# A change to a kernel

A Trainium2 kernel in raw Bass. Each change is traced through the code before it is run; then its result is given, and at the end why.

## The inputs

From the reference program:

~~~python
D_MODEL = 1024
BATCH = 1
SEQ = 256
DEPTH = 2
GRID_W = 64
CTX_LEN = 256
D_MIX = D_MODEL
GROUP_W = D_MIX // 4
GLA_HEADS = 4
GLA_DV = GROUP_W // GLA_HEADS
GLA_DK = GLA_DV // 2
GLA_QK_W = GLA_HEADS * GLA_DK
GLA_GATE_RANK = 16
GLA_GATE_NORM = 16.0
GLA_CHUNK = 64
CONF_WIDTH = 31
SC_WIDTH = 3
POOL_WINDOWS = (2, 4, 8, 16)
POOL_GROUPS = 4
POOL_GW = GROUP_W // POOL_GROUPS
N_GROUPS = 4
EXPERTS_PER_GROUP = 8
N_EXPERTS = N_GROUPS * EXPERTS_PER_GROUP
TOP_K_INNER = 2
D_EXPERT = D_MODEL // 2
MOE_BLOCK = 256
NORM_EPS = 1e-6
IN_SPLITS = (GLA_QK_W, GLA_QK_W, GROUP_W, GROUP_W, GLA_GATE_RANK, GLA_GATE_RANK,
             2 * GROUP_W, GROUP_W, GROUP_W, GROUP_W, GROUP_W)
N_IN = 2 * GLA_QK_W + 2 * GLA_GATE_RANK + 8 * GROUP_W
kernel_name = 'hybrid_parallel_group_flow_block'
_drawn_inputs = setup_inputs
def setup_inputs(seed: int = 0) -> dict:
    key = jax.random.key(seed)
    keys = iter(jax.random.split(key, 32))
    def rnd(shape, scale):
        return jax.random.normal(next(keys), shape, jnp.float32) * scale
    L, D = DEPTH, D_MODEL
    return {
        'x': rnd((BATCH, SEQ, D), 1.0),
        'c': rnd((BATCH, D), 1.0),
        'ctx': rnd((BATCH, CTX_LEN, D), 1.0),
        'c_ctx': rnd((D,), 1.0),
        'w_mod': rnd((L, D, 6 * D), 0.5 * D ** -0.5),
        'b_mod': rnd((L, 6 * D), 0.02),
        'g_norm1': 1.0 + rnd((L, D), 0.05),
        'g_norm2': 1.0 + rnd((L, D), 0.05),
        'w_in': rnd((L, D, N_IN), D ** -0.5),
        'gla_w_gate_f': rnd((L, GLA_GATE_RANK, GLA_QK_W), GLA_GATE_RANK ** -0.5),
        'gla_b_gate_f': rnd((L, GLA_QK_W), 0.1),
        'gla_w_gate_b': rnd((L, GLA_GATE_RANK, GLA_QK_W), GLA_GATE_RANK ** -0.5),
        'gla_b_gate_b': rnd((L, GLA_QK_W), 0.1),
        'gla_g_out': 1.0 + rnd((L, GROUP_W), 0.05),
        'conf_w_dw': rnd((L, CONF_WIDTH, GROUP_W), CONF_WIDTH ** -0.5),
        'conf_b_dw': rnd((L, GROUP_W), 0.02),
        'conf_ln_g': 1.0 + rnd((L, GROUP_W), 0.05),
        'conf_ln_b': rnd((L, GROUP_W), 0.02),
        'sc_w_dw': rnd((L, SC_WIDTH, GROUP_W), SC_WIDTH ** -0.5),
        'pool_w': rnd((L, POOL_GROUPS, POOL_GW, POOL_GW), POOL_GW ** -0.5),
        'pool_scale': 1.0 + rnd((L, GROUP_W), 0.1),
        'w_out': rnd((L, D_MIX, D), D_MIX ** -0.5),
        'router_w_group': rnd((L, D, N_GROUPS), D ** -0.5),
        'router_b_group': rnd((L, N_GROUPS), 0.01),
        'router_w_expert': rnd((L, D, N_EXPERTS), D ** -0.5),
        'router_b_expert': rnd((L, N_EXPERTS), 0.01),
        'expert_w_in': rnd((L, N_EXPERTS, D, 2 * D_EXPERT), D ** -0.5),
        'expert_w_out': rnd((L, N_EXPERTS, D_EXPERT, D), D_EXPERT ** -0.5),
        'g_final': 1.0 + rnd((D,), 0.05),
    }
def setup_inputs(seed=0):
    import zlib
    import numpy as np
    out = dict(_drawn_inputs(seed))
    spreads = {}
    factors = {'c_ctx': 2.983,
     'gla_w_gate_f': 2.752,
     'gla_b_gate_f': 5.475,
     'gla_w_gate_b': 3.403,
     'gla_b_gate_b': 8.0,
     'gla_g_out': 5.184,
     'conf_b_dw': 5.134,
     'conf_ln_g': 5.796,
     'conf_ln_b': 21.34,
     'router_b_group': 14.404,
     'router_b_expert': 21.91,
     'pool_scale': 3.177}
    for name, (base, spread) in spreads.items():
        noise = np.random.default_rng([zlib.crc32(name.encode()), seed]).standard_normal(out[name].shape)
        drawn = base * np.exp(spread * noise) if base else spread * noise
        out[name] = jnp.asarray(drawn.astype(out[name].dtype))
    for name, factor in factors.items():
        out[name] = (out[name] * factor).astype(out[name].dtype)
    return out
~~~

## The kernel

This version passes the check below. Parts that the changes do not touch are left out, as marked.

~~~python
import numpy as np
from contextlib import ExitStack
import concourse.bass as bass
from concourse import mybir
ALU = mybir.AluOpType
ACT = mybir.ActivationFunctionType
F32 = mybir.dt.float32
BF16 = mybir.dt.bfloat16
I32 = mybir.dt.int32
U32 = mybir.dt.uint32
AX_X = mybir.AxisListType.X
P = 128
D = 1024
KT = D // P
DEPTH = 2
# ... lines 16 to 18 left out
TILES = (SEQ + CTX) // P
GRID_W = 64
ROWS = SEQ // GRID_W
# ... lines 22 to 26 left out
RANK = 16
# ... lines 28 to 34 left out
NG = 4
EPG = 8
NE = NG * EPG
# ... lines 38 to 41 left out
AHEAD = BUFS - 1
BLK = 64
HALF = D // 2
# ... lines 45 to 50 left out
PADW = 8
PX = GRID_W + 2 * PADW
POOL_X = ROWS * PX
# ... lines 54 to 57 left out
def _const_layout():
    at = 0
# ... lines 60 to 93 left out
        nt = layer_tiles(l)
# ... lines 95 to 113 left out
def psum_jobs(l):
    nt = layer_tiles(l)
    jobs = [(("mod", 0), "A"), (("mod", 1), "A"), (("modT", 0), "D"), (("mod", 2), "A"), (("mod", 3), "A"),
            (("modT", 1), "D"), (("vec",), "D")]
    jobs += [(("norm", 0, k), "AD"[k % 2]) for k in range(KT)]
    jobs += [(("cgate", 0), "A"), (("ca", 0), "D"), (("cgate", 1), "A"), (("ca", 1), "D")]
# ... lines 120 to 136 stand in the diff
            jobs += [(("ty", t - 1), "A")]
    jobs += [(("ty", nt - 1), "A")]
# ... lines 139 to 147 stand in the diff
        self.keys = [k for k, _ in jobs]
        self.readers = [c for _, c in jobs]
        self.at = {k: i for i, k in enumerate(self.keys)}
# ... lines 151 to 173 left out
def build(nc, t_in, out):
    ctx = ExitStack()
    with ctx:
# ... lines 177 to 183 left out
        gates = sb("gates", [P, 2, D])
# ... lines 185 to 187 left out
        zT = sb("zT", [P, TILES * P])
# ... lines 189 to 196 left out
        wrt = sb("wrt", [P, KT, NE + NG])
        rbias = sb("rbias", [P, 1])
# ... lines 199 to 201 left out
        msb = sb("msb", [P, 2, 512])
# ... lines 203 to 215 left out
        hd = nc.dram_tensor("h_rows", [2 * TILES * P, HALF], F32, kind="Internal").ap()
        gd = nc.dram_tensor("gate_rows", [2 * 2 * DEPTH, D], F32, kind="Internal").ap()
        yd = nc.dram_tensor("y_rows", [2 * 2 * TILES * P, HALF], F32, kind="Internal").ap()
# ... lines 219 to 224 left out
        def bc(ap, axis, n):
            v = ap.unsqueeze(axis)
            shape = list(v.shape)
            shape[axis] = n
            return v.broadcast_to(shape)
        ident = const("ident")
        ones = const("ones")
        slot = [ring[:, s * SLOT:(s + 1) * SLOT] for s in range(6)]
        aT = actT[:, :].rearrange("p (k t) -> p k t", k=KT)
# ... lines 234 to 237 left out
        sg = conv[:, 0:1024].rearrange("p (m t) -> p m t", m=2)
        glu = conv[:, 1024:2048].rearrange("p (m t) -> p m t", m=2)
# ... lines 240 to 255 left out
        htok = states[:, 0:4096].rearrange("p (t d) -> p t d", t=TILES)
        oneh = work[:, 4096:6144].bitcast(BF16).rearrange("p (n s) -> p n s", s=512)
        iota = work[:, 2048:2560]
# ... lines 259 to 270 left out
        yin = states[:, 0:4096].rearrange("p (b j d) -> p b j d", b=2, j=2)
# ... lines 272 to 290 left out
        pos = sm(2 * TILES).rearrange("p (j t) -> p j t", j=2)
        cnt = sm(9)
# ... lines 293 to 296 left out
        lgT = work[:, 3328:3840]
        made, read_a, read_d = sem("made"), sem("read_a"), sem("read_d")
# ... lines 299 to 303 left out
        s_mpar = sem("modulation_params_loaded")
        s_par = sem("params_loaded")
        s_gs = sem("gate_rows_stored")
        s_gb = sem("gates_loaded")
        s_dve, s_act, s_pool = sem("vector_step"), sem("scalar_step"), sem("pool_step")
        s_setup = sem("pool_zeroed")
# ... lines 310 to 317 left out
        s_u = sem("conf_u_ready")
        s_sq = sem("conf_squared")
# ... lines 320 to 328 left out
        s_hd = sem("h_rows_stored")
        s_M = sem("choices_ready")
        s_oneh = sem("positions_onehot")
# ... lines 332 to 340 left out
        x_idx, x_gath, x_t1, x_xeT, x_g1, x_raw, x_t2, x_sil, x_hT, x_g2, x_y, x_scat = [
            [sem(f"x_{n}{l}") for l in range(DEPTH)] for n in x_names]
        s_w1 = sem("first_output_weighted")
        s_yin = [sem("y_loaded0"), sem("y_loaded1")]
# ... lines 345 to 350 left out
        jobs = PsumJobs([j for l in range(DEPTH) for j in psum_jobs(l)])
        chunks = Ring()
        for l in range(DEPTH):
            for n, key in enumerate(stream(l)):
                chunks.add(key, n % 4)
# ... lines 356 to 362 stand in the diff
            eng.wait_ge(made, i + 1)
            return PS[i % 8]
        def done(ins, who, l, *key):
            i = jobs.at[(l,) + key]
            jobs.taken[who].append(i)
            assert jobs.taken[who] == sorted(jobs.taken[who]) and jobs.upto[i][who] == len(jobs.taken[who]), key
            return ins.then_inc(read_a if who == "A" else read_d, 1)
        def got(eng, who, l, *key):
            eng.wait_ge(read_a if who == "A" else read_d, jobs.upto[jobs.at[(l,) + key]][who])
# ... lines 372 to 380 left out
        def yin_loads(l, t):
            b = t % 2
            return sum((LAYER_T[q] - b + 1) // 2 for q in range(l)) + t // 2 + 1
# ... lines 384 to 390 stand in the diff
        WIN = [(C_CONF, C_SC), (C_SC, C_XP), (C_XP, N_IN), (C_Q, C_G), (C_G, C_CONF)]
        ewin = t_in["expert_w_in"].rearrange("l e (p h k) n -> (l e) h p (k n)", h=2, k=4)
# ... lines 393 to 406 left out
        def route(dve, link, tt, ts, stt, shift_scale, l, nt):
            N = nt * P
# ... lines 409 to 411 left out
            bank = take(dve, l, "routerT")
# ... lines 413 to 422 stand in the diff
            rev4, rev32 = bc(const("rev4"), 1, nt), bc(const("rev32"), 1, nt)
# ... lines 424 to 441 left out
                    link(stt(lm, oh, -4.0 * BIG, lm, ALU.mult, ALU.add))
# ... lines 443 to 449 stand in the diff
                tt(rhs[j][:, 0:nt, NE:], oh, bc(hi[:, j, :], 2, NE), ALU.mult)
            bank = take(dve, l, "pos")
# ... lines 452 to 456 left out
            red(pos[:, 0, 0:nt], t1, ALU.add)
            link(red(pos[:, 1, 0:nt], t2, ALU.add))
# ... lines 459 to 466 stand in the diff
            done(ins, "D", l, "cnt")
            got(dve, "D", l, "cnt")
            red(cnt[0:NE, 8:9], cnt[0:NE, 1:8], ALU.add).then_inc(s_nb, 1)
# ... lines 470 to 491 left out
            dve.memset(stab[:, :, NE:], 2000000)
# ... lines 493 to 498 stand in the diff
        def _(sp):
            sp.dma_start(craw[:, 0, :], t_in["c"][0].rearrange("(p k) -> p k", k=KT)).then_inc(s_c, 16)
            sp.dma_start(craw[:, 1, :], t_in["c_ctx"].rearrange("(p k) -> p k", k=KT)).then_inc(s_c, 16)
            for l in range(DEPTH):
                for local, key in enumerate(stream(l)):
                    s, _ = chunks.where[key]
                    n = key[2]
                    if local >= 2:
                        sp.wait_ge(slot_ready[chunks.where[stream(l)[local - 2]][0]],
# ... lines 508 to 514 stand in the diff
                        sp.wait_ge(expert_free, NE * l - (s < 3))
                    if key[1] == "mod":
                        src = wmod[l][:, :, n * 512:(n + 1) * 512]
                    elif key[1] == "win":
                        src = win[l][:, :, WIN[n][0]:WIN[n][1]]
                    else:
                        src = wout[l][:, 4 * (1 - n):4 * (1 - n) + 4, :]
                    sp.dma_start(slot_view(key), src).then_inc(slot_ready[s], 16)
                for e in range(2):
                    for c in range(3):
                        s = 3 * e + c
                        if s < 4:
                            key = [k for k in stream(l) if chunks.where[k][0] == s][-1]
                            sp.wait_ge(made, jobs.at[last_use(key)] + 1)
                        else:
                            sp.wait_ge(made, jobs.at[(l, "out", LAYER_T[l] - 1, 1)] + 1)
                        src = ewout[NE * l + e] if c == 2 else ewin[NE * l + e, c]
                        sp.dma_start(slot[s], src).then_inc(slot_ready[s], 16)
                with sp.Fori(1, NE // 2) as pair:
                    e0 = pair * 2
                    for par in range(2):
                        sp.wait_ge(expert_free, e0 + (NE * l + par - 1))
                        sp.sem_inc(s_paced, 1)
                        for c in range(3):
# ... lines 539 to 545 left out
                            if c == 2:
                                src = ewout[bass.ds(e0 + (NE * l + par), 1), :, :].rearrange("o p n -> (o p) n")
                            else:
                                src = ewin[bass.ds(e0 + (NE * l + par), 1), c, :, :].rearrange("o p n -> (o p) n")
                            sp.dma_start(slot[3 * par + c], src).then_inc(slot_ready[3 * par + c], 16)
            for t in range(XT_TILES):
                sp.wait_ge(s_fin, t + 1)
                sp.dma_start(out[0, t * P:(t + 1) * P, :], X[:, t, :]).then_inc(s_out, 16)
            sp.wait_ge(s_out, 16 * XT_TILES)
        @block.gpsimd
        def _(pool):
# ... lines 557 to 561 left out
            pool.memset(csil[:, :, :], 0.0).then_inc(s_setup, 1)
            pool.memset(poolw[:, :, :], 0.0).then_inc(s_setup, 1)
            pool.memset(wgate[:, :], 0.0).then_inc(s_setup, 1)
            pool.memset(zT[:, :], 1.0).then_inc(s_setup, 1)
            for b in range(BUFS):
                pool.dma_start(spare[:, b:b + 1], t_in["c"][0, P * b:P * (b + 1)].rearrange("(p o) -> p o", o=1)) \
                    .then_inc(m_scat[b], 16)
# ... lines 569 to 584 stand in the diff
                pool.memset(S0, 0.0).then_inc(s_setup, 1)
                n = POOL_N if nt == TILES else POOL_X
                for m in range(2):
                    got(pool, "A", l, "pool", m)
                    a, b, src = pA, pB, pin[:, m, :]
# ... lines 590 to 595 left out
                    for q in range(2 if nt == TILES else 1):
                        for h, s in ((0, a), (1, b)):
# ... lines 598 to 601 left out
                                return z[ph, 0:POOL_X].rearrange("p (r w) -> p r w", r=ROWS)[:, :, PADW:PADW + GRID_W]
# ... lines 603 to 609 stand in the diff
                            pool.wait_ge(made, jobs.at[(l, "score", t - 1, d)] + 1)
                        got(pool, "A", l, "tq", d)
# ... lines 612 to 628 stand in the diff
                def gather(buf, e, value):
# ... lines 630 to 636 left out
                def gather_x(b, k, e):
                    at = (b + 1) * (NE + AHEAD) + e
                    pool.tensor_copy(gidx_x[:, :], row_g[:, bass.ds(at, 1)]).then_inc(x_idx[l], 1)
                    pool.tensor_copy(sidx_x[:, :], row_s[:, bass.ds(at, 1)]).then_inc(x_idx[l], 1)
# ... lines 641 to 655 left out
                row_g = gtab[:, :, :].rearrange("p b e -> p (b e)")
# ... lines 657 to 662 stand in the diff
                        pool.wait_ge(m_t1, e0 + (m0 + i + 1))
# ... lines 664 to 683 left out
                    pool.wait_ge(m_scat[i], 16 * ((NE // BUFS) * (l + 1) + 1))
# ... lines 685 to 694 stand in the diff
            def link(ins):
# ... lines 696 to 698 left out
            def copy(o, i, func=ACT.Copy, **kw):
                return act.activation(o, i, func, **kw)
            def load_params(l):
                n = 0
                def ld(o, i):
                    nonlocal n
                    act.dma_start(o, i).then_inc(s_par, 16)
                    n += 1
                b = t_in["b_mod"][l].rearrange("(i p k) -> p i k", p=P, k=KT)
                act.dma_start(bmod[:, :, :], b).then_inc(s_mpar, 16)
                for i in range(2):
                    src = t_in[f"g_norm{i + 1}"][l].rearrange("(p k) -> p k", k=KT)
                    act.dma_start(gnorm[:, i, :], src).then_inc(s_mpar, 16)
                row = lambda name: t_in[name][l:l + 1, :]
                ld(vecs[0:CONF_K, :], t_in["conf_w_dw"][l])
                ld(vecs[V_CB:V_CB + 1, :], row("conf_b_dw"))
                ld(vecs[V_LG:V_LG + 1, :], row("conf_ln_g"))
                ld(vecs[V_LB:V_LB + 1, :], row("conf_ln_b"))
                ld(vecs[V_SC:V_SC + SC_K, :], t_in["sc_w_dw"][l])
                ld(vecs[V_PS:V_PS + 1, :], row("pool_scale"))
                ld(wgate[0:RANK, 0:QK_W], t_in["gla_w_gate_f"][l])
                ld(wgate[RANK:2 * RANK, QK_W:2 * QK_W], t_in["gla_w_gate_b"][l])
                ld(wgate[2 * RANK:2 * RANK + 1, 0:QK_W], row("gla_b_gate_f"))
                ld(wgate[2 * RANK:2 * RANK + 1, QK_W:2 * QK_W], row("gla_b_gate_b"))
                ld(gout[:, :], row("gla_g_out").broadcast_to([P, GROUP_W]))
                for g in range(4):
                    h = 64 * (g % 2)
# ... lines 726 to 742 stand in the diff
                elif l and t < LAYER_T[l - 1]:
                    act.wait_ge(s_comb, sum(LAYER_T[:l - 1]) + t + 1)
                link(act.activation(xn[:, t, :], X[:, t, :], ACT.Square, accum_out=ss[:, t:t + 1]))
# ... lines 746 to 754 stand in the diff
                        root_of_squares(l, n, t)
                    if t >= 1 and l < DEPTH:
# ... lines 757 to 765 stand in the diff
                    for v in range(2 if tiles == TILES else 1):
                        ins = act.activation(aT[:, k, 256 * v:256 * v + 256], bank[:, 256 * v:256 * v + 256],
# ... lines 768 to 770 left out
            for l in range(DEPTH):
                nt = LAYER_T[l]
# ... lines 773 to 784 stand in the diff
                    bank = take(act, l, "cgate", m)
                    done(copy(sg[:, m, 0:N], bank[:, 0:N], ACT.Sigmoid), "A", l, "cgate", m)
# ... lines 787 to 792 left out
                act.wait_ge(s_setup, 4 + 2 * (l + 1))
                for m in range(2):
# ... lines 795 to 797 left out
                    if nt == TILES:
# ... lines 799 to 805 stand in the diff
                    ins = copy(o, bank[:, :].rearrange("p (t d c) -> p t d c", t=2, d=2), ACT.Abs)
                    done(ins, "A", l, "zw", i)
                got(act, "A", l, "zw", 1)
# ... lines 809 to 819 stand in the diff
                    bank = take(act, l, "cum", i)
# ... lines 821 to 847 left out
                for t in range(nt):
# ... lines 849 to 853 left out
                    if t >= 2:
                        act.wait_ge(s_y, sum(LAYER_T[:l]) + t - 1)
# ... lines 856 to 858 left out
                    copy(so, so, ACT.Sqrt, bias=const("eps"), scale=1.0 / DV).then_inc(s_ro, 1)
# ... lines 860 to 863 left out
# ... lines 864 to 886 stand in the diff
                    act.wait_ge(made_sem, value)
                    copy(r, bank[:, :]).then_inc(up, 1)
                def silu(bank, s, made_sem, value, up):
                    act.wait_ge(made_sem, value)
                    copy(s, bank[:, :].rearrange("p (k n) -> p k n", k=4)[:, :, 0:BLK], ACT.Silu).then_inc(up, 1)
# ... lines 892 to 908 left out
        def _(pe):
            mm = pe.matmul
            tr = pe.transpose
            freed = {"A": 0, "D": 0}
            def open_(l, *key):
                i = jobs.at[(l,) + key]
                assert i == jobs.next, (key, jobs.keys[jobs.next])
                jobs.next += 1
                if i >= 8:
                    for c in jobs.readers[i - 8]:
                        if jobs.upto[i - 8][c] > freed[c]:
                            freed[c] = jobs.upto[i - 8][c]
                            pe.wait_ge(read_a if c == "A" else read_d, freed[c])
                return PS[i % 8]
# ... lines 923 to 934 left out
            def mod_T(l, i):
                got(pe, "A", l, "mod", 2 * i + 1)
                bank = open_(l, "modT", i)
                for h in range(2):
                    rows = msb[:, h, :].rearrange("p (q k) -> p k q", k=KT)
                    for k in range(KT):
                        ins = mm(bank[64 * h:64 * h + 64, 2 * k:2 * k + 2], rows[:, k, :], const("sel"),
                                 start=True, stop=True)
                ins.then_inc(made, 1)
# ... lines 944 to 951 left out
            for l in range(DEPTH):
                nt = LAYER_T[l]
                N = nt * P
# ... lines 955 to 969 left out
                def channels(w, m, *key):
# ... lines 971 to 974 left out
                    return ins.then_inc(made, 1)
# ... lines 976 to 987 left out
# ... lines 988 to 994 stand in the diff
                    bank = open_(l, "zw", i)
                    for t in range(2):
                        a = (2 * i + t) * P
# ... lines 998 to 1014 stand in the diff
                    ins = mm(bank[:, 0:N], ones, sg[:, m, 0:N], start=m == 0, stop=m == 1)
                ins.then_inc(made, 1)
                got(pe, "D", l, "zw", 1)
                for i, name in enumerate(("cum_f", "after", "cum_b", "prev")):
                    bank = open_(l, "cum", i)
                    mm(bank[:, :], const(name), la[:, i // 2, :, :].rearrange("p t c -> p (t c)"), start=True,
                       stop=True).then_inc(made, 1)
# ... lines 1022 to 1026 left out
                ins.then_inc(made, 1)
                w = chunk(l, "win", 3)
                for t in range(TILES):
# ... lines 1030 to 1038 left out
                    for m in range(2):
                        bank = open_(l, "pm", m)
                        rows = pin[:, m, 0:POOL_X].rearrange("p (r w) -> p r w", r=ROWS)[:, :, PADW:PADW + GRID_W]
# ... lines 1042 to 1048 left out
                for d in range(2):
# ... lines 1050 to 1052 left out
                    for name, j in (("tq", 0), ("tk", 1)):
# ... lines 1054 to 1056 left out
                        ins.then_inc(made, 1)
                for t in (2, 3, 0, 1):
                    for par in range(2):
# ... lines 1060 to 1064 left out
                        ins.then_inc(made, 1)
                got(pe, "A", l, "tk", 1)
                n_y = sum(LAYER_T[:l])
                def rows_T(t):
                    pe.wait_ge(s_y, n_y + t + 1)
                    bank = open_(l, "ty", t)
# ... lines 1071 to 1082 stand in the diff
                        pe.wait_ge(s_S, l + 1)
                    bank = open_(l, "o", t)
# ... lines 1085 to 1095 left out
                    ins.then_inc(made, 1)
# ... lines 1097 to 1104 left out
                for t in range(nt):
                    got(pe, "A", l, "ty", t)
                    for h in range(2):
# ... lines 1108 to 1112 left out
                        ins.then_inc(made, 1)
                norm_T(l, 1, nt)
                got(pe, "A", l, "norm", 1, KT - 2)
# ... lines 1116 to 1122 stand in the diff
                for t in range(nt):
                    ins = tr(bank[:, t * (NE + NG):(t + 1) * (NE + NG)], lgT[0:NE + NG, t * P:(t + 1) * P],
                             ident[0:NE + NG, 0:NE + NG])
                ins.then_inc(made, 1)
                for t in range(nt):
                    for h in range(2):
                        bank = open_(l, "htok", t, h)
                        for k in range(4):
                            ins = tr(bank[:, k * P:(k + 1) * P], aT[:, 4 * h + k, t * P:(t + 1) * P], ident)
# ... lines 1132 to 1138 stand in the diff
                for t in range(nt):
# ... lines 1140 to 1142 left out
                ins.then_inc(made, 1)
                bank = open_(l, "cnt")
# ... lines 1145 to 1164 stand in the diff
                got(pe, "D", l, "extra")
# ... lines 1166 to 1231 left out
        def _(dve):
# ... lines 1233 to 1242 left out
            def invert_rms(l, n, t):
                dve.wait_ge(s_ss, norm_base(l, n) + t + 1)
                dve.reciprocal(rstd[:, t:t + 1], rstd[:, t:t + 1]).then_inc(s_rstd, 1)
            def combine(l, t):
                dve.wait_ge(s_w1, sum(LAYER_T[:l]) + t + 1)
                if t == 0:
                    dve.wait_ge(s_gb, 16 * GATE_LOADS[l, 5])
                y1, y2 = yin[:, t % 2, 0, :], yin[:, t % 2, 1, :]
                link(stt(y1, y2, wt[:, 1, t:t + 1], y1, ALU.mult, ALU.add))
                link(tt(y1, y1, gates[:, t // XT_TILES, :], ALU.mult))
                tt(X[:, t, :], X[:, t, :], y1, ALU.add).then_inc(s_comb, 1)
            def shift_scale(l, i):
                n, what = (0, i) if i < 2 else (1, i - 3)
                bank = take(dve, l, "modT", i)
                m = bank[:, 0:2 * KT].rearrange("p (k v) -> p v k", v=2)
                b = bc(bmod[:, i, :], 1, 2)
                if i in (2, 5):
                    done(tt(gvec[:, i // 5, :, :], m, b, ALU.add), "D", l, "modT", i)
                    return
                if what == 0:
                    done(tt(modv[:, n, 0, :, :], m, b, ALU.add), "D", l, "modT", i)
                else:
                    ins = tt(mt, m, b, ALU.add)
                    done(ins, "D", l, "modT", i)
                    got(dve, "D", l, "modT", i)
                    stt(modv[:, n, 1, :, :], mt, 1.0, bc(gnorm[:, n, :], 1, 2), ALU.add,
                        ALU.mult).then_inc(s_modv, 1)
# ... lines 1270 to 1315 left out
            for l in range(DEPTH):
                nt = LAYER_T[l]
# ... lines 1318 to 1337 stand in the diff
                    bank = take(dve, l, "ca", m)
# ... lines 1339 to 1346 left out
                dve.sem_inc(s_u, 1)
# ... lines 1348 to 1404 left out
                def masked(t):
                    for d in range(2):
                        bank = take(dve, l, "score", t, d)
                        mask = bc(const("cum_b" if d else "cum_f"), 1, HEADS)
                        ins = tt(scm[:, d, :].rearrange("p (h i) -> p h i", h=HEADS),
                                 bank[:, :].rearrange("p (h i) -> p h i", h=HEADS), mask, ALU.mult)
                        done(ins, "D", l, "score", t, d)
                masked(0)
                for n in range(1, NCH):
                    for d in range(2):
                        c, p = ORDER[d][n], ORDER[d][n - 1]
                        v = step(stt(S[:, d, c, :], S[:, d, p, :], dec[:, d, c:c + 1], S[:, d, c, :], ALU.mult, ALU.add))
# ... lines 1417 to 1431 stand in the diff
                    dve.tensor_reduce(so, sq, AX_X, ALU.add).then_inc(s_so, 1)
# ... lines 1433 to 1441 left out
                dve.wait_ge(s_gb, 16 * GATE_LOADS[l, 2])
# ... lines 1443 to 1517 left out
~~~

## The check

Each version is built for the chip and then run in the instruction-level simulator with its race detector on. The run must end, and the outputs must be finite and agree with the reference within bounds. A version can fail by a data race, a semaphore race, a deadlock, NaN or inf, wrong values, a read of memory that it has not written, or a refusal by the build. The simulator fills memory that was never written with NaN and refuses most reads of bytes that still belong to an earlier tile.

## Change 1, to the kernel above

~~~diff
--- before.py
+++ after.py
@@ -120,17 +120,19 @@
     jobs += [(("scb", 0), "A"), (("scb", 1), "A"), (("scc", 0), "A"), (("scc", 1), "A")]
     jobs += [(("scx", 0), "D"), (("scx", 1), "D"), (("pool", 0), "A"), (("pool", 1), "A")]
     jobs += [(("z",), "A")]
-    jobs += [(("zw", 0), "AD"), (("zw", 1), "AD")]
+    jobs += [(("zw", 0), "AD"), (("zw", 1), "AD"), (("mean",), "D")]
     jobs += [(("g", t), "A") for t in range(nt)]
-    jobs += [(("mean",), "D"), (("var",), "A")]
+    jobs += [(("var",), "A")]
     jobs += [(("cum", i), "A") for i in range(4)] + [(("dec",), "A")]
     jobs += [(("qkv", 0), "A"), (("pm", 0), "D"), (("pm", 1), "D")]
     jobs += [(("qkv", t), "A") for t in range(1, TILES)]
     jobs += [(("mod", 4), "A"), (("mod", 5), "A")]
     jobs += [(("tq", 0), "A"), (("tk", 0), "A"), (("modT", 2), "D"), (("tq", 1), "A"), (("tk", 1), "A")]
     jobs += [(("kv", t, par), "D") for t in (2, 3, 0, 1) for par in range(2)]
+    jobs += [(("score", 0, 0), "D"), (("score", 0, 1), "D")]
     for t in range(nt):
-        jobs += [(("score", t, 0), "D"), (("score", t, 1), "D")]
+        if t + 1 < nt:
+            jobs += [(("score", t + 1, 0), "D"), (("score", t + 1, 1), "D")]
         jobs += [(k, "A" if k[0] == "mod" else "D") for k in fillers(l).get(t, [])]
         jobs += [(("o", t), "AD")]
         if t:
@@ -139,9 +141,9 @@
     jobs += [(("out", t, h), "D") for t in range(nt) for h in range(2)]
     jobs += [(("norm", 1, k), "AD"[k % 2]) for k in range(KT)]
     jobs += [(("router",), "A"), (("routerT",), "D")]
-    jobs += [(("htok", t, h), "AD"[h]) for t in range(nt) for h in range(2)]
-    jobs += [(("mod", 10), "A"), (("mod", 11), "A"), (("modT", 5), "D")]
-    jobs += [(("pos",), "D"), (("cnt",), "D"), (("slots",), "D"), (("extra",), "D")]
+    jobs += [(("htok", t, h), "A") for t in range(nt) for h in range(2)]
+    jobs += [(("mod", 10), "A"), (("mod", 11), "A")]
+    jobs += [(("pos",), "D"), (("cnt",), "D"), (("slots",), "D"), (("extra",), "D"), (("modT", 5), "D")]
     return [((l,) + k, c) for k, c in jobs]
 class PsumJobs:
     def __init__(self, jobs):
@@ -356,7 +358,7 @@
             for e in range(NE):
                 for c in range(3):
                     chunks.add((l, "expert", e, c), 3 * (e % 2) + c)
-        N_PAR = 19
+        N_PAR = 21
         LAYER_T = [layer_tiles(l) for l in range(DEPTH)]
         def take(eng, l, *key):
             i = jobs.at[(l,) + key]
@@ -384,7 +386,7 @@
         GATE_LOADS = {}
         for l in range(DEPTH):
             for i in (2, 5):
-                GATE_LOADS[l, i] = max(GATE_LOADS.values(), default=0) + (2 if l < DEPTH - 1 else 1)
+                GATE_LOADS[l, i] = len(GATE_LOADS) + 1
         wmod = [t_in["w_mod"][l].rearrange("(p k) n -> p k n", k=KT) for l in range(DEPTH)]
         win = [t_in["w_in"][l].rearrange("(p k) n -> p k n", k=KT) for l in range(DEPTH)]
         wout = [t_in["w_out"][l].rearrange("(k p) n -> p k n", p=P) for l in range(DEPTH)]
@@ -413,10 +415,6 @@
             ins = dve.tensor_copy(big_t(logit), bank[:, 0:nt * (NE + NG)].rearrange("p (t n) -> p t n", t=nt))
             done(ins, "D", l, "routerT")
             got(dve, "D", l, "routerT")
-            for t in range(nt):
-                bank = take(dve, l, "htok", t, 1)
-                ins = dve.tensor_copy(htok[:, t, HALF:D], bank[:, :])
-                done(ins, "D", l, "htok", t, 1)
             lg, le = big_t(logit)[:, :, NE:], big_t(logit)[:, :, 0:NE]
             gm, cm, dv, e2, den, pg, v1, v2 = [small_t(z) for z in rr]
             d4, e4, c4, o4 = [big_t(z) for z in r4]
@@ -443,7 +441,6 @@
             tt(M, oh1, oh2, ALU.add).then_inc(s_M, 1)
             ins = tt(dv, v2, v1, ALU.subtract)
             ins.then_inc(s_ddh, 1)
-            shift_scale(l, 5)
             hi = const(f"hi{l}").rearrange("p (j t) -> p j t", j=2)
             for j, oh in enumerate((oh1, oh2)):
                 ts(rhs[j][:, 0:nt, 0:NE], oh, const("tok1"), None, ALU.mult)
@@ -459,8 +456,8 @@
             dve.wait_ge(s_iota, l + 1)
             for j in range(2):
                 for t in range(nt):
-                    ins = ts(oneh[:, j * nt + t, 0:N], iota[:, 0:N], pos[:, j, t:t + 1], None, ALU.is_equal)
-            ins.then_inc(s_oneh, 1)
+                    ts(oneh[:, j * nt + t, 0:N], iota[:, 0:N], pos[:, j, t:t + 1], None,
+                       ALU.is_equal).then_inc(s_oneh, 1)
             bank = take(dve, l, "cnt")
             link(dve.tensor_copy(cnt[0:NE, 0:1], bank[0:NE, 0:1]))
             ins = ts(cnt[0:NE, 1:8], const("thr", NE)[:, 0:7], bank[0:NE, 0:1], None, ALU.is_lt)
@@ -493,6 +490,7 @@
             bank = take(dve, l, "extra")
             ins = dve.tensor_copy(xtab[0:1, :], bank[0:1, 0:2 * NE])
             done(ins, "D", l, "extra")
+            shift_scale(l, 5)
         GATHERS = [len(range(b, NE + AHEAD, BUFS)) for b in range(BUFS)]
         block = ctx.enter_context(nc.Block())
         @block.sync
@@ -508,7 +506,7 @@
                                    chunks.where[stream(l)[local - 2]][1])
                     if l and local == 4:
                         for b in range(2):
-                            sp.wait_ge(s_yin[b], 32 * yin_loads(l - 1, LAYER_T[l - 1] - 2 + b))
+                            sp.wait_ge(s_yin[b], 16 * yin_loads(l - 1, LAYER_T[l - 1] - 2 + b))
                     if local >= 4:
                         sp.wait_ge(made, jobs.at[last_use(stream(l)[local - 4])] + 1)
                     elif l:
@@ -569,16 +567,17 @@
             for l in range(DEPTH):
                 nt = LAYER_T[l]
                 vs = 2 if l < DEPTH - 1 else 1
-                def load_gates(i):
+                def store_gates(i):
                     g = i // 5
                     got(pool, "D", l, "modT", i)
                     row = 2 * (2 * l + g)
                     pool.dma_start(gd[row:row + 2, :].rearrange("v (p k) -> p v k", k=KT),
                                    gvec[:, g, :, :]).then_inc(s_gs, 16)
+                def load_gates(i):
+                    g = i // 5
                     pool.wait_ge(s_gs, 16 * (2 * l + g + 1))
-                    for v in range(vs):
-                        pool.dma_start(gates[:, v, :], gd[row + v:row + v + 1, :].broadcast_to([P, D])) \
-                            .then_inc(s_gb, 16)
+                    row = 2 * (2 * l + g)
+                    pool.dma_start(gates[:, 0:vs, :], bc(gd[row:row + vs, :], 0, P)).then_inc(s_gb, 16)
                 if l:
                     pool.wait_ge(s_comb, sum(LAYER_T[:l]))
                 pool.memset(pin[:, :, :], 0.0).then_inc(s_setup, 1)
@@ -603,7 +602,6 @@
                             link(pool.tensor_tensor(mid(s), mid(s), mid(inv), ALU.mult))
                             link(pool.tensor_tensor(mid(src), mid(s), mid(src), ALU.subtract))
                     pool.sem_inc(s_pdiff, 1)
-                load_gates(2)
                 for t in range(nt):
                     for d in range(2):
                         if t:
@@ -612,17 +610,20 @@
                         pool.tensor_tensor(qbd[:, d, :].rearrange("p (h i) -> p h i", h=HEADS),
                                            bc(qdT[:, d, t * P:(t + 1) * P], 1, HEADS), bc(const("heads"), 2, P),
                                            ALU.mult).then_inc(s_qbd, 1)
+                    if t == 0:
+                        store_gates(2)
+                load_gates(2)
                 pool.wait_ge(made, jobs.at[(l, "router")] + 1)
                 pool.iota(iota, pattern=[[1, 512]], base=0, channel_multiplier=0,
                           allow_small_or_imprecise_dtypes=True).then_inc(s_iota, 1)
                 pool.wait_ge(s_res, sum(LAYER_T[:l + 1]))
-                load_gates(5)
-                got(pool, "D", l, "extra")
+                pool.wait_ge(made, jobs.at[(l, "slots")] + 1)
                 pool.memset(xg[:, :, :], 0.0).then_inc(s_pool, 1)
                 pool.memset(xg_x, 0.0).then_inc(s_pool, 1)
                 steps[0] += 2
                 pool.wait_ge(s_pool, steps[0])
-                pool.wait_ge(s_hd, 16 * sum(LAYER_T[:l + 1]))
+                got(pool, "D", l, "extra")
+                pool.wait_ge(s_hd, 16 * (l + 1))
                 rows_h = hd[0:2 * nt * P, :]
                 rows_y = yd[0:4 * nt * P, :]
                 m0 = (NE + 1) * l
@@ -657,6 +658,8 @@
                 row_s = stab[:, :, :].rearrange("p b e -> p (b e)")
                 for e in range(AHEAD):
                     gather(e, e, (NE + AHEAD) * l + e + 1)
+                store_gates(5)
+                load_gates(5)
                 with pool.Fori(0, NE // BUFS) as turn:
                     e0 = turn * BUFS
                     for i in range(BUFS):
@@ -685,10 +688,8 @@
                 for t in range(nt):
                     if t >= 2:
                         pool.wait_ge(s_comb, sum(LAYER_T[:l]) + t - 1)
-                    for j in range(2):
-                        a = 2 * P * (j * nt + t)
-                        src = yd[a:a + 2 * P, :].rearrange("(p h) n -> p (h n)", h=2)
-                        pool.dma_start(yin[:, t % 2, j, :], src).then_inc(s_yin[t % 2], 16)
+                    src = yd[0:4 * nt * P, :].rearrange("(j t p h) n -> t p j (h n)", j=2, t=nt, h=2)[t]
+                    pool.dma_start(yin[:, t % 2, :, :], src).then_inc(s_yin[t % 2], 16)
         @block.scalar
         def _(act):
             steps = [0]
@@ -726,17 +727,22 @@
                     ld(poolw[h:h + 64, g // 2, h:h + 64], t_in["pool_w"][l, g])
                 ld(wre[:, :, :], t_in["router_w_expert"][l].rearrange("(p k) n -> p k n", k=KT))
                 ld(wrg[:, :, :], t_in["router_w_group"][l].rearrange("(p k) n -> p k n", k=KT))
-                ld(rbias[0:NE, :], t_in["router_b_expert"][l:l + 1, :].rearrange("o n -> n o"))
-                ld(rbias[NE:NE + NG, :], t_in["router_b_group"][l:l + 1, :].rearrange("o n -> n o"))
+                for g in (0, 64):
+                    ld(rbias[g:g + NE, :], t_in["router_b_expert"][l:l + 1, :].rearrange("o n -> n o"))
+                    ld(rbias[g + NE:g + NE + NG, :], t_in["router_b_group"][l:l + 1, :].rearrange("o n -> n o"))
                 assert n == N_PAR, n
             act.dma_start(cst[:, :], t_in["consts"]).then_inc(s_cst, 16)
             act.dma_start(X[:, 0:XT_TILES, :], t_in["x"][0].rearrange("(t p) d -> p t d", p=P)).then_inc(s_in, 16)
             act.dma_start(X[:, XT_TILES:, :], t_in["ctx"][0].rearrange("(t p) d -> p t d", p=P)).then_inc(s_in, 16)
-            act.wait_ge(s_setup, 4)
-            load_params(0)
+            act.wait_ge(s_setup, 1)
             act.wait_ge(s_c, 32)
             for v in range(2):
                 act.activation(csil[:, :, v], craw[:, v, :], ACT.Silu).then_inc(s_csil, 1)
+            act.wait_ge(s_setup, 4)
+            load_params(0)
+            def mod_rows(l, n):
+                bank = take(act, l, "mod", n)
+                done(copy(msb[:, n % 2, :], bank[:, :]), "A", l, "mod", n)
             def root_of_squares(l, n, t):
                 if n == 1:
                     act.wait_ge(s_res, sum(LAYER_T[:l]) + t + 1)
@@ -746,9 +752,12 @@
                 copy(rstd[:, t:t + 1], ss[:, t:t + 1], ACT.Sqrt, bias=const("eps"), scale=1.0 / D).then_inc(s_ss, 1)
             def norm(l, n, tiles):
                 outputs = LAYER_T[l - 1] if l and n == 0 else 0
+                if outputs and l < DEPTH:
+                    mod_rows(l, 0)
+                    mod_rows(l, 1)
                 for t in range(-1 if outputs else 0, tiles + 1):
                     if t + 1 < outputs:
-                        act.wait_ge(s_yin[(t + 1) % 2], 32 * yin_loads(l - 1, t + 1))
+                        act.wait_ge(s_yin[(t + 1) % 2], 16 * yin_loads(l - 1, t + 1))
                         y1 = yin[:, (t + 1) % 2, 0, :]
                         copy(y1, y1, scale=wt[:, 0, t + 1:t + 2]).then_inc(s_w1, 1)
                     if 0 <= t < tiles:
@@ -757,9 +766,9 @@
                         act.wait_ge(s_rstd, norm_base(l, n) + t)
                         act.activation(xn[:, t - 1, :], X[:, t - 1, :], ACT.Copy,
                                        scale=rstd[:, t - 1:t]).then_inc(s_xn, 1)
-            def mod_rows(l, n):
-                bank = take(act, l, "mod", n)
-                done(copy(msb[:, n % 2, :], bank[:, :]), "A", l, "mod", n)
+                    if outputs and l < DEPTH and t == 1:
+                        mod_rows(l, 2)
+                        mod_rows(l, 3)
             def modulate(l, n, tiles):
                 for k in range(0, KT, 2):
                     bank = take(act, l, "norm", n, k)
@@ -773,12 +782,13 @@
                 N = nt * P
                 vs = 2 if l < DEPTH - 1 else 1
                 n_y = sum(LAYER_T[:l])
-                for n in range(4):
-                    mod_rows(l, n)
                 if l == 0:
                     act.wait_ge(s_cst, 16)
                     act.wait_ge(s_in, 32)
                 norm(l, 0, TILES)
+                if l == 0:
+                    for n in range(4):
+                        mod_rows(l, n)
                 act.wait_ge(s_modv, 2 * l + 1)
                 modulate(l, 0, TILES)
                 for m in range(2):
@@ -799,7 +809,9 @@
                         ins = copy(pin[:, m, POOL_X + PADW:POOL_X + PADW + CTX], bank[:, SEQ:SEQ + CTX])
                     done(ins, "A", l, "pool", m)
                 bank = take(act, l, "z")
-                done(copy(zT[0:2 * RANK, :], bank[0:2 * RANK, :]), "A", l, "z")
+                for t in range(TILES):
+                    ins = copy(zT[0:2 * RANK, t * P:(t + 1) * P], bank[2 * RANK * t:2 * RANK * (t + 1), 0:P])
+                done(ins, "A", l, "z")
                 for i in range(2):
                     bank = take(act, l, "zw", i)
                     o = lab[:, :, 2 * i:2 * i + 2, :].rearrange("p d t c -> p t d c")
@@ -809,11 +821,11 @@
                 flat = lab.rearrange("p d t c -> p (d t c)")
                 link(copy(flat, flat, ACT.Exp, scale=-1.0))
                 copy(flat, flat, ACT.Ln, bias=1.0).then_inc(s_lab, 1)
+                got(act, "D", l, "mean")
+                copy(sg[:, :, 0:N], glu[:, :, 0:N], ACT.Square).then_inc(s_sq, 1)
                 for t in range(nt):
                     bank = take(act, l, "g", t)
                     done(copy(qkvg[:, t, 512:768], bank[:, 0:256], ACT.Silu), "A", l, "g", t)
-                got(act, "D", l, "mean")
-                copy(sg[:, :, 0:N], glu[:, :, 0:N], ACT.Square).then_inc(s_sq, 1)
                 bank = take(act, l, "var")
                 done(copy(u[:, 0, 0:N], bank[:, 0:N], ACT.Sqrt, bias=const("eps"), scale=1.0 / GROUP_W), "A", l, "var")
                 for i, outs in enumerate((((0, 1.0), (1, -1.0)), ((2, 1.0),), ((3, 1.0), (4, -1.0)), ((5, 1.0),))):
@@ -864,23 +876,26 @@
                 act.wait_ge(s_modv, 2 * l + 2)
                 modulate(l, 1, nt)
                 bank = take(act, l, "router")
-                done(copy(lgT[0:NE + NG, 0:N], bank[0:NE + NG, 0:N], ACT.Identity, bias=rbias[0:NE + NG, :]),
-                     "A", l, "router")
+                for g in range(2):
+                    rows = slice(64 * g, 64 * g + NE + NG)
+                    ins = copy(lgT[0:NE + NG, N // 2 * g:N // 2 * (g + 1)], bank[rows, 0:N // 2], ACT.Identity,
+                               bias=rbias[rows, :])
+                done(ins, "A", l, "router")
                 for t in range(nt):
-                    bank = take(act, l, "htok", t, 0)
-                    done(copy(htok[:, t, 0:HALF], bank[:, :]), "A", l, "htok", t, 0)
+                    for h in range(2):
+                        bank = take(act, l, "htok", t, h)
+                        done(copy(htok[:, t, HALF * h:HALF * (h + 1)], bank[:, :]), "A", l, "htok", t, h)
+                got(act, "A", l, "htok", nt - 1, 1)
+                dst = hd[0:2 * nt * P, :].rearrange("(t p h) n -> p t (h n)", t=nt, h=2)
+                act.dma_start(dst, htok[:, 0:nt, :]).then_inc(s_hd, 16)
                 mod_rows(l, 10)
                 mod_rows(l, 11)
                 act.wait_ge(s_ddh, 2 * l + 1)
                 copy(r4[1][:, 0:nt, :], r4[0][:, 0:nt, :], ACT.Exp).then_inc(s_eg, 1)
-                for t in range(nt):
-                    got(act, "A", l, "htok", t, 0)
-                    got(act, "D", l, "htok", t, 1)
-                    dst = hd[2 * P * t:2 * P * (t + 1), :].rearrange("(p h) n -> p (h n)", h=2)
-                    act.dma_start(dst, htok[:, t, :]).then_inc(s_hd, 16)
                 act.wait_ge(s_ddh, 2 * l + 2)
                 copy(rr[3][:, 0:nt], rr[2][:, 0:nt], ACT.Exp).then_inc(s_eg, 1)
                 got(act, "D", l, "extra")
+                got(act, "D", l, "modT", 5)
                 if l + 1 < DEPTH:
                     load_params(l + 1)
                 def hidden(bank, r, made_sem, value, up):
@@ -988,7 +1003,9 @@
                 w = chunk(l, "win", 4)
                 bank = open_(l, "z")
                 for k in range(KT):
-                    ins = mm(bank[0:2 * RANK, :], w[:, k, 256:288], aT[:, k, :], start=k == 0, stop=k == KT - 1)
+                    for t in range(TILES):
+                        ins = mm(bank[2 * RANK * t:2 * RANK * (t + 1), 0:P], w[:, k, 256:288],
+                                 aT[:, k, t * P:(t + 1) * P], start=k == 0, stop=k == KT - 1)
                 ins.then_inc(made, 1)
                 got(pe, "A", l, "z")
                 for i in range(2):
@@ -998,17 +1015,17 @@
                         ins = mm(bank[:, 256 * t:256 * t + 256], zT[0:2 * RANK + 1, a:a + P],
                                  wgate[0:2 * RANK + 1, :], start=True, stop=True)
                     ins.then_inc(made, 1)
+                pe.wait_ge(s_u, l + 1)
+                bank = open_(l, "mean")
+                for m in range(2):
+                    ins = mm(bank[:, 0:N], ones, u[:, m, 0:N], start=m == 0, stop=m == 1)
+                ins.then_inc(made, 1)
                 for t in range(nt):
                     bank = open_(l, "g", t)
                     for k in range(KT):
                         ins = mm(bank[:, 0:256], aT[:, k, t * P:(t + 1) * P], w[:, k, 0:256], start=k == 0,
                                  stop=k == KT - 1)
                     ins.then_inc(made, 1)
-                pe.wait_ge(s_u, l + 1)
-                bank = open_(l, "mean")
-                for m in range(2):
-                    ins = mm(bank[:, 0:N], ones, u[:, m, 0:N], start=m == 0, stop=m == 1)
-                ins.then_inc(made, 1)
                 pe.wait_ge(s_sq, l + 1)
                 bank = open_(l, "var")
                 for m in range(2):
@@ -1071,12 +1088,16 @@
                     for m in range(2):
                         ins = tr(bank[:, m * P:(m + 1) * P], qkvg[:, t, 512 + m * P:640 + m * P], ident)
                     ins.then_inc(made, 1)
-                for t in range(nt):
+                def scores(t):
                     for d in range(2):
                         pe.wait_ge(s_qbd, 2 * (n_y + t) + d + 1)
                         bank = open_(l, "score", t, d)
                         mm(bank[:, :], kiT[:, d, t * P:(t + 1) * P], qbd[:, d, :], start=True,
                            stop=True).then_inc(made, 1)
+                scores(0)
+                for t in range(nt):
+                    if t + 1 < nt:
+                        scores(t + 1)
                     for k in fillers(l).get(t, []):
                         (mod_product if k[0] == "mod" else mod_T)(l, k[1])
                     if t == 0:
@@ -1116,7 +1137,9 @@
                 got(pe, "D", l, "norm", 1, KT - 1)
                 bank = open_(l, "router")
                 for k in range(KT):
-                    ins = mm(bank[0:NE + NG, 0:N], wrt[:, k, :], aT[:, k, 0:N], start=k == 0, stop=k == KT - 1)
+                    for g in range(2):
+                        ins = mm(bank[64 * g:64 * g + NE + NG, 0:N // 2], wrt[:, k, :],
+                                 aT[:, k, N // 2 * g:N // 2 * (g + 1)], start=k == 0, stop=k == KT - 1)
                 ins.then_inc(made, 1)
                 got(pe, "A", l, "router")
                 bank = open_(l, "routerT")
@@ -1132,7 +1155,6 @@
                         ins.then_inc(made, 1)
                 mod_product(l, 10)
                 mod_product(l, 11)
-                mod_T(l, 5)
                 pe.wait_ge(s_M, l + 1)
                 M = l32[5]
                 bank = open_(l, "pos")
@@ -1145,20 +1167,21 @@
                 for t in range(nt):
                     ins = mm(bank[0:NE, 0:1], M[:, t, :], ones[:, 0:1], start=t == 0, stop=t == nt - 1)
                 ins.then_inc(made, 1)
-                pe.wait_ge(s_oneh, l + 1)
                 bank = open_(l, "slots")
-                for b in range(2 * nt):
-                    for i in range(2 * nt):
+                for i in range(2 * nt):
+                    pe.wait_ge(s_oneh, 2 * sum(LAYER_T[:l]) + i + 1)
+                    for b in range(2 * nt):
                         for w in range(2):
                             ins = mm(bank[BLK * w:BLK * (w + 1), 2 * NE * b:2 * NE * (b + 1)],
                                      oneh[:, i, BLK * b:BLK * (b + 1)], rhs[i // nt][:, i % nt, :],
-                                     start=i == 0, stop=i == 2 * nt - 1)
+                                     start=i == b == 0, stop=i == 2 * nt - 1, skip_group_check=True)
                 ins.then_inc(made, 1)
                 pe.wait_ge(s_nb, l + 1)
                 bank = open_(l, "extra")
                 mm(bank[0:1, 0:NE], cnt[0:NE, 8:9], const("before", NE)[:, 0:NE], start=True, stop=True)
                 mm(bank[0:1, NE:2 * NE], cnt[0:NE, 8:9], const("ident", NE)[:, 0:NE], start=True,
                    stop=True).then_inc(made, 1)
+                mod_T(l, 5)
                 for c, s in (("A", read_a), ("D", read_d)):
                     pe.wait_ge(s, jobs.upto[jobs.next - 1][c])
                     freed[c] = jobs.upto[jobs.next - 1][c]
@@ -1318,20 +1341,26 @@
                 N = nt * P
                 vs = 2 if l < DEPTH - 1 else 1
                 n_y = sum(LAYER_T[:l])
-                dve.wait_ge(s_mpar, 16 * 3 * (l + 1))
-                shift_scale(l, 0)
-                shift_scale(l, 1)
+                for t in range(TILES + 1):
+                    if l and t == 0:
+                        dve.wait_ge(s_mpar, 16 * 3 * (l + 1))
+                        shift_scale(l, 0)
+                    if l and t < LAYER_T[l - 1]:
+                        combine(l - 1, t)
+                    if t:
+                        invert_rms(l, 0, t - 1)
+                    if l and t == 1:
+                        shift_scale(l, 1)
+                if l == 0:
+                    dve.wait_ge(s_mpar, 16 * 3)
+                    shift_scale(l, 0)
+                    shift_scale(l, 1)
                 bank = take(dve, l, "vec")
                 ins = dve.tensor_copy(chv[:, :, :], bank[:, 0:2 * VEC_ROWS].rearrange("p (m v) -> p m v", m=2))
                 done(ins, "D", l, "vec")
                 got(dve, "D", l, "vec")
                 dve.tensor_copy(wrt[:, :, 0:NE], wre[:, :, :])
                 dve.tensor_copy(wrt[:, :, NE:], wrg[:, :, :])
-                for t in range(TILES + 1):
-                    if l and t < LAYER_T[l - 1]:
-                        combine(l - 1, t)
-                    if t:
-                        invert_rms(l, 0, t - 1)
                 dve.wait_ge(s_modv, 2 * l + 1)
                 modulate(l, 0, TILES)
                 for m in range(2):
@@ -1417,15 +1446,15 @@
                     dve.wait_ge(s_dve, v)
                 dve.sem_inc(s_S, 1)
                 for t in range(nt):
-                    if t:
-                        masked(t)
+                    bank = take(dve, l, "o", t)
+                    if t + 1 < nt:
+                        masked(t + 1)
                     for k in fillers(l).get(t, []):
                         if k[0] == "modT":
                             shift_scale(l, k[1])
                     got(dve, "A", l, "g", t)
                     g = qkvg[:, t, 512:768]
                     link(tt(g, g, gout[:, :], ALU.mult))
-                    bank = take(dve, l, "o", t)
                     got(dve, "A", l, "o", t)
                     sq = ex[:, t % 2, 0:2, :].rearrange("p t c -> p (t c)").rearrange("p (h v) -> p h v", h=HEADS)
                     so = sso[:, HEADS * t:HEADS * (t + 1)]
~~~

### Trace

1. Hunks in order.
 - `psum_jobs`: `mean` goes ahead of `g`; `score` runs one tile ahead of `o`; all `htok` become "A"; `modT 5` goes last.
 - `N_PAR` 19→21; `GATE_LOADS` counts one load per key.
 - `route`: DVE `htok` copies removed, `s_oneh` per one-hot write, `shift_scale(l, 5)` moved last.
 - SP: `s_yin` threshold 32→16 per load.
 - Pool: gate store and load split and moved; `xg` memset waits on `made` of `slots`; `s_hd` per layer; one yin DMA per tile.
 - ACT: `rbias` copied at 64; `csil` before params; `mod_rows` inside or after `norm`; `z` and `router` evacuations split; square before `g`; one `hd` store.
 - PE: `z` in four column tiles, `router` in two, `mean` earlier, scores ahead, `slots` with i outer, `mod_T(l, 5)` last.
 - DVE: norm loop before `vec`; `take` of `o` before `masked(t + 1)`.

2. `z`. TILES = 4, so outputs lie at partitions 0, 32, 64, 96, columns 0:128, each with `start=k == 0`. The Trainium skill's PSUM page says `first_mm` clears the bank only over the 32-partition quadrants written, so the four interleaved groups do not clear one another. The TensorE page allows column starts 0/32/64/96. ACT moves 32 rows each into `zT[0:32, t*P:...]`, and `done` sits on the last of four in-order copies. Row 32 keeps the 1.0 from the memset. Closed.

3. `router`. NE+NG = 36. Outputs are 0:36 and 64:100, zero regions quadrants 0–1 and 2–3, disjoint. N/2 is 256, then 128. Input and bias both start at 64. Who writes `rbias[64:100]`? The new `for g in (0, 64)` writes 64:96 and 96:100, and its two extra loads match 19+2 = 21. `lgT` columns 0:N are covered by the two halves. Closed.

4. `slots`. With i = 0, b = 0, the w = 0 and w = 1 matmuls set `start` and clear their two quadrants over the whole bank. For i = 0, b = 1..7 the bits are clear at columns 64b, so they overwrite; i = 1..7 accumulate. Columns are disjoint: 8×64 = 512 fp32, one bank. In the old order a start per b would also have worked; with i outer only the single start is right, and `start=i == b == 0` gives it. DVE increments `s_oneh` 2·nt times: layer 0 ends at 8, layer 1 waits from 2·4+1 = 9 to 12. DVE issues the j,t loop in index order j*nt+t = i. The `rhs` writes precede `pos` work on the same queue. Closed.

5. Gates. `GATE_LOADS` gives 1, 2, 3, 4 and each load increments 16 once. The `bc(gd[row:row + vs, :], 0, P)` source is [128, vs, 1024], equal to the destination. Store 2 waits for `modT 2`, made before `kv`; formerly the same wait stood before every `qbd`, so placing it after the t = 0 pair cannot starve scores. Overwriting `gates`: load 2 is behind `s_comb` of the earlier layer, load 5 behind `s_res`. `modT 5` is made after `extra`; the Pool reaches `store_gates(5)` after the first gathers, and PE and DVE need nothing from it before `modT 5`. ACT waits on `modT 5` before `load_params(l + 1)` rewrites `bmod`. PE's end-of-routing wait on `jobs.next - 1` includes that bank. Closed.

6. `hd` and yin. Row of `hd` is 2P·t + 2p + h in both forms. ACT waits for its own last `htok` copy before the DMA; the Pool waits 16·(l+1), and later yin loads over the same `states` bytes come after. The yin source row is 2P(j·nt + t) + 2p + h, unchanged; both j arrive under one count. For layer 0, t = 2: `yin_loads` = 2, so 32 on `s_yin[0]`, and two loads have been issued. Combine reads y2 behind `s_w1`, which follows that wait. Closed.

7. Startup. ACT waits `s_setup` 1, which the first Pool memset, `csil`, meets. Layer 0: ACT norms need only X, constants and DVE's reciprocals; DVE's loop for l = 0 takes no bank. Then mods 0..3 and shifts 0, 1. No cycle.

8. Layer 1 interleave. ACT: mod 0, 1; t = -1 weights y 0; t = 0 weights y 1 and waits combine 0; t = 1 weights y 2 (its load needs combine 0), waits combine 1 and rstd 0, then mods 2, 3. DVE: shift 0, combine 0, combine 1, reciprocal 0, shift 1. DVE's shift 1 needs ACT's mods 2 and 3, whose predecessors are combine 1 and reciprocal 0, both earlier on DVE. SP's fifth transfer waits for yin tiles 2 and 3, which need combines 1 and 2. If the first four transfers carry mods 0..3, shift 1 does not need the fifth; the stream order is left out. `msb` reuse: PE makes `modT 0` before mod 2. `vec` is job 6 of the layer, and the ring wants its bank again at job 14, norm 7; DVE takes it right after its loop. No cycle in printed lines.

9. Scores. Does `masked(t + 1)` overwrite `scm` while `o(t)` reads it? `bank = take(dve, l, "o", t)` now precedes it, so the matmul has finished. PE's `scores(t + 1)` needs `qbd`, which needs `made` of score t: met. While DVE waits for `o(t)`, the score t+1 banks are unread; opening `o(t)` blocks only if it lies 8 jobs later, which needs six fillers in one non-final tile. `fillers` is left out; products 6..9 and two transposes make six in total, so all would have to share one t. That remains a small risk.

10. Orders in `done`. D: `score(t+1)`, `modT`, `o(t)` matches DVE. Then routerT, pos, cnt, slots, extra, modT 5 matches. A: z, zw, g, var; router, htok, mod 10, 11 matches. For `mean`, PE waits `s_u`, incremented after DVE's `ca` work; ACT's square waits on DVE's `mean`. `g` follows and still uses `w` of win 4. DVE's lines up to `mean` are left out, so a wait there on `g` cannot be excluded, but the printed wait on `g` is far later.

11. `xg` memset. It used to follow DVE's `extra` and now follows `made` of `slots`. PE's reads of `oneh`, `rhs` and DVE's reads of `iota` are over by then. What DVE still touches includes the `slots` bank, `gtab`, `stab`, `cnt`, `xtab`. Where `xg` lives is left out, so overlap cannot be decided; `got(pool, "D", l, "extra")` still stands before the tables are read.

12. Weighing. No printed line gives a fault. Residual risks are the unseen placement of `xg` (a race) and of the fillers (a deadlock). The riskiest visible new access is `masked(t + 1)` over `scm`, closed by the earlier `take` of `o`; next is the single start in `slots`, closed by the cleared bits. A pass is forecast.

Verdict before the run: it passes the check (chance of passing: 80 in 100).

### Result

The version passed the check.

## Why change 1 passed

A near version produced NaN or inf:

~~~text
NonfiniteError: y_rows has 131072 nan elements, 50%
~~~

From that version to this one:

~~~diff
--- before.py
+++ after.py
@@ -1175,5 +1175,5 @@
                             ins = mm(bank[BLK * w:BLK * (w + 1), 2 * NE * b:2 * NE * (b + 1)],
                                      oneh[:, i, BLK * b:BLK * (b + 1)], rhs[i // nt][:, i % nt, :],
-                                     start=i == 0, stop=i == 2 * nt - 1, skip_group_check=True)
+                                     start=i == b == 0, stop=i == 2 * nt - 1, skip_group_check=True)
                 ins.then_inc(made, 1)
                 pe.wait_ge(s_nb, l + 1)
~~~

The place that could most easily break is the `slots` product. The loop now runs `i` outside `b`, so all 2·nt blocks `b` (8 in layer 0) accumulate in one bank at the same time. The deciding rule is on the Trainium skill's PSUM page: a start clears the written-bits of the whole bank over the quadrants written, and a matmul without start overwrites where the bit is clear.

`start=i == b == 0` starts once for each 64-partition half `w`. Blocks 1 to 7 find clear bits and overwrite; the products for i = 1 to 7 then add.

The near version has `start=i == 0`. Its start for b = 1 clears block 0's bits, and so on up to b = 7. At i = 1 blocks 0 to 6 overwrite, so the i = 0 entries there, choice j = 0 of token tile 0, are lost.

The message fits: one `yin` load reads 128·2·1024 = 262144 elements, and 131072 is its j = 0 half. Likely those `y_rows` were never scattered, so the load met the NaN fill; the message does not name the tile. All of that half being NaN fits positions below 448, outside block 7.

In the kernel before the change, the same `start=i == 0` was safe because `b` was outside: each block finished before the next start, which clears bits, not data.

On a chip. No chip run of this version is shown, and a pass in the simulator leaves that open.

The trace in hindsight. Step 4 decided it: with `i` outer "only the single start is right", and the near run agrees. Step 12 ranks the `scm` write above it, though the near version's failure is in `slots`.

One statement of step 8 is false. Step 8 says yin tiles 2 and 3 "need combines 1 and 2". The Pool waits for `s_comb` at t - 1 counts, so tile 2 needs combine 0 and tile 3 needs combine 1, in that step's own numbering. The order still has no cycle.

Steps 8, 9, 10 and 11 rested partly on left-out lines: the stream order, the fillers, DVE's lines before `mean` and the place of `xg`. The pass shows that none of these failed in the simulator.

To carry over. When a loop swap makes several accumulation groups open at once in one PSUM bank and quadrant, check that only the first matmul there carries the start flag and that the groups use disjoint columns.
